# A change to a kernel

A Trainium2 kernel in Tile. Each change is traced through the code before it is run; then its result is given, and at the end why.

## The inputs

From the reference program:

~~~python
D_MODEL = 1024
BATCH = 1
SEQ = 512
DEPTH = 1
CHUNK = 64
LEFT_CHUNKS = 8
BAND = (LEFT_CHUNKS + 1) * CHUNK
N_HEADS = 8
HEAD_DIM = 64
ATTN_W = N_HEADS * HEAD_DIM
CONV_W = D_MODEL // 2
CONV_K = 3
MAX_REL_PAST = 256
NUM_REL = (CHUNK - 1) + MAX_REL_PAST + 1
PLE_DIM = 256
N_GROUPS = 4
EXPERTS_PER_GROUP = 8
N_EXPERTS = N_GROUPS * EXPERTS_PER_GROUP
TOP_K = 2
D_EXPERT = 512
BLK = 128
EPS = 1e-6
IN_WIDTHS = [ATTN_W, ATTN_W, ATTN_W, CONV_W, CONV_W, CONV_W, D_MODEL, D_MODEL]
IN_TOTAL = sum(IN_WIDTHS)
SPLITS = [int(v) for v in np.cumsum(IN_WIDTHS)[:-1]]
DEPTH_2 = 2
N_META = 16
N_A_LAYERS = DEPTH_2 // 2
N_B_LAYERS = DEPTH_2 - N_A_LAYERS
POOL_WINDOWS = (2, 4, 8, 16)
N_POOL_GROUPS = len(POOL_WINDOWS)
POOL_GROUP_DIM = D_MODEL // N_POOL_GROUPS
N_Q_HEADS = D_MODEL // HEAD_DIM
N_KV_HEADS = max(1, N_Q_HEADS // 8)
GROUP = N_Q_HEADS // N_KV_HEADS
ATTN_DIM = N_Q_HEADS * HEAD_DIM
KV_DIM = N_KV_HEADS * HEAD_DIM
WINDOW = 128
BLOCK = 128
N_BUCKETS = 32
def setup_inputs(seed=0):
    out = dict(first_inputs(seed))
    for name, value in second_inputs(seed + 1).items():
        if name != "x":
            out[name + "_2"] = value
    return out
def setup_inputs(seed=0):
    import zlib
    import numpy as np
    out = dict(_drawn_inputs(seed))
    spreads = {}
    factors = {'g_q': 6.283,
     'g_k': 4.637,
     'b_group': 41.143,
     'b_router': 3.684,
     'g_ple': 30.944,
     'b_ple_gate': 32.838,
     'b_k_2': 51.991,
     'b_q_2': 5.808,
     'sinks_2': 8.0}
    for name, (base, spread) in spreads.items():
        noise = np.random.default_rng([zlib.crc32(name.encode()), seed]).standard_normal(out[name].shape)
        drawn = base * np.exp(spread * noise) if base else spread * noise
        out[name] = __import__('jax').numpy.asarray(drawn.astype(out[name].dtype))
    for name, factor in factors.items():
        out[name] = (out[name] * factor).astype(out[name].dtype)
    return out
~~~

## The kernel

This version passes the check below. Parts that the changes do not touch are left out, as marked.

~~~python
import math
from collections import deque
from contextlib import ExitStack
import numpy as np
import concourse.bass as bass
import concourse.tile as tile
from concourse import mybir
from concourse.masks import make_identity
F32 = mybir.dt.float32
F32R = mybir.dt.float32r
F16 = mybir.dt.float16
BF16 = mybir.dt.bfloat16
I32 = mybir.dt.int32
AF = mybir.ActivationFunctionType
OP = mybir.AluOpType
AX = mybir.AxisListType
P = 128
D = 1024
S = 512
NT = S // P
KC = D // P
EPS = 1e-6
NEG = -1e30
N_META = 16
L2 = S + N_META
HALF = L2 // 2
D_FF = 2816
FC = D_FF // P
N_E = 32
U = 2048
SL = 64
WIDE = {"wide": 6, "wide2": 2}
TURN = 2
# ... lines 34 to 39 stand in the diff
def bcast(ap, n):
    return bass.AP(tensor=ap.tensor, offset=ap.offset, ap=[[0, n]] + [list(x) for x in ap.ap])
class Rows:
    def __init__(self, net, ats):
        self.net, self.nc, self.ats = net, net.nc, ats
    def choose(self, j):
        n = len(self.ats)
        if j == 0:
            self.one = self.net.picks.tile([P, NT, 2, SL], F32, tag="one", name="one", bufs=2)[:, :, :n]
        self.nc.vector.tensor_tensor(self.one[:, :, j], self.net.slot[:, None, :].to_broadcast([P, NT, SL]),
                                     self.ats[j][:, :, None].to_broadcast([P, NT, SL]), OP.is_equal)
    def gather(self, k0):
        n = len(self.ats)
        if k0 % 4 == 0:
            self.ps = self.net.tmp()[:, :4 * n * SL].rearrange("p (k a) -> p k a", k=4)
        for k in range(k0, k0 + 2):
            for t in range(NT):
                self.nc.tensor.matmul(self.ps[:, k % 4], self.net.n2[t][:, k * P:(k + 1) * P],
                                      self.one[:, t].rearrange("p j s -> p (j s)"), start=t == 0, stop=t == NT - 1)
    def split(self, k0):
        n = len(self.ats)
        if k0 == 0:
            self.x = self.net.pw.tile([P, 2, KC, 2 * SL], F32R, tag="xT", name="xT", bufs=2)[:, :n]
        x = self.x[:, :, k0:k0 + 4].rearrange("p j k a -> p k j a")
        self.net.split(x[:, :, :, :SL], x[:, :, :, SL:], self.ps.rearrange("p k (j s) -> p k j s", j=n))
class Block:
    def __init__(self, net, pool, rows, j, si, y2):
        self.net, self.nc, self.pool = net, net.nc, pool
        self.rows, self.j, self.si, self.y2 = rows, j, si, y2
        self.ps, self.sb, self.py = [None, None], [None, None], None
    def mm(self, i, k0, w, n=4):
        if k0 == 0:
            self.ps[i] = self.net.acc()
        for r in range(n):
            for k, x in enumerate(w(r)):
                kc = k0 + r
                self.nc.tensor.matmul(self.ps[i], self.rows.x[:, self.j, kc], x, start=kc + k == 0, stop=kc == KC - 1 and k == 1)
    def evac(self, i):
        sb = self.sb[i] = self.pool.tile([P, 4, P], F32, tag="gu", name="gu")
        self.nc.scalar.copy(sb.rearrange("q fc p -> q p fc"), self.ps[i].rearrange("q (p fc) -> q p fc", fc=4))
    def fold(self, i):
        if i == 0:
            self.pt = self.net.tmp()
        for fc in range(4):
            c0 = 256 * i + SL * fc
            self.nc.tensor.matmul(self.pt[:, c0:c0 + SL], self.sb[i][:, fc], self.net.sel, start=True, stop=True)
    def silu(self):
        self.hd = self.pool.tile([P, 256], F32, tag="hd", name="hd")
        self.nc.scalar.activation(self.hd, self.pt[:, 0:256], AF.Silu)
    def mult(self):
        self.nc.vector.tensor_tensor(self.hd, self.pt[:, 256:512], self.hd, OP.mult)
# ... lines 91 to 98 stand in the diff
                for k, x in enumerate(w(fc - f0, slice(512 * hf, 512 * hf + 512))):
                    self.nc.tensor.matmul(self.py[hf], self.hT[:, fc], x, start=fc + k == 0, stop=fc == 3 and k == 1)
    def add(self):
        self.ys = self.pool.tile([SL, D], F32, tag="ys", name="ys")
        for hf in range(2):
            y = self.ys[:, 512 * hf:512 * hf + 512]
            self.nc.scalar.copy(y, self.py[hf][SL:, :])
            self.nc.vector.tensor_tensor(y, self.py[hf][:SL, :], y, OP.add)
    def scatter(self):
        return self.nc.gpsimd.indirect_dma_start(
            out=self.y2, out_offset=bass.IndirectOffsetOnAxis(ap=self.si(), axis=0), in_=self.ys, in_offset=None,
            bounds_check=2 * S - 1, oob_is_err=False)
class Net:
    def __init__(self, ctx, tc, a):
        self.ctx, self.tc, self.nc, self.a = ctx, tc, tc.nc, a
        nc = self.nc
        pool = lambda name, bufs, **k: ctx.enter_context(tc.tile_pool(name=name, bufs=bufs, **k))
        self.const = pool("const", 1)
        self.small = pool("small", 4)
        self.ps = pool("ps", 1, space=bass.MemoryType.PSUM)
        self.dram = pool("scratch", 1, space=bass.MemoryType.DRAM)
        self.wp = pool("wp", 1)
        self.keep = pool("keep", 1, reuse_waits="tile")
        self.front = ExitStack()
        self.wide = self.front.enter_context(tc.tile_pool(name="wide", bufs=1, reuse_waits="tile"))
        self.n_ = 0
        self.wr, self.wn, self.raw_wide, self.cut_wide = 0, 0, (0,), (0,)
        c = self.const
        self.ident = c.tile([P, P], F32, name="ident")
        make_identity(nc, self.ident)
        self.mhalf = c.tile([P, 8], F32, name="mhalf")
        nc.gpsimd.memset(self.mhalf, -0.5)
        self.eps = c.tile([P, 8], F32, name="eps")
        nc.gpsimd.memset(self.eps, EPS)
        self.h = self.rows()
    def rows(self):
        x = []
        for _ in range(2):
            self.n_ += 1
            y = self.keep.tile([P, 2 * D], F32, tag="h", bufs=2, name=f"h{self.n_}")
            x += [y[:, :D], y[:, D:]]
        return x
    def acc(self, name="acc"):
        self.n_ += 1
        return self.ps.tile([P, 512], F32, tag="acc", bufs=6, name=f"{name}{self.n_}")
    def tmp(self, name="tmp"):
        self.n_ += 1
        return self.ps.tile([P, 512], F32, tag="tmp", bufs=2, name=f"{name}{self.n_}")
    def load(self, src, shape):
        ra, rb = shape
        assert ra * rb <= U
        self.n_ += 1
        at = self.raw_wide[self.wr % len(self.raw_wide)]
        if at == 1:
            raw = self.slab8()
        elif at == 2:
            raw = self.keep.tile([P, 4 * L2], F32, tag="y", bufs=2, name=f"raw{self.n_}")
        elif at == 3:
            raw = self.keep.tile([P, 2 * D], F32, tag="h", bufs=2, name=f"raw{self.n_}")
        else:
            raw = self.wp.tile([P, U], F32, tag="raw", bufs=2, name=f"raw{self.n_}")
        raw = raw[:, :ra * rb]
        self.wr += 1
        self.nc.sync.dma_start(raw.rearrange("p (a b) -> p a b", a=ra), src)
        step = min(ra, U // 2 // rb)
        return raw, shape, step, [None] * -(-ra // step)
    def slab8(self, tag="wide"):
        self.n_ += 1
        return self.wide.tile([P, U], F32, tag=tag, bufs=WIDE[tag], name=f"{tag}{self.n_}")
    def pair(self, tag="wide"):
        return [self.slab8(tag).bitcast(F32R).rearrange("p (a b) -> p a b", a=4) for _ in range(2)]
    def conv(self, w, i):
        raw, (ra, rb), step, parts = w
        k = min(step, ra - i * step)
        self.n_ += 1
        if self.cut_wide[self.wn % len(self.cut_wide)]:
            x = self.slab8("wide2").bitcast(F32R)
            t = [x[:, :U // 2], x[:, U // 2:]]
        else:
            t = [self.wp.tile([P, U // 2], F32R, tag=tag, bufs=4, name=f"{tag}{self.n_}") for tag in ("whi", "wlo")]
# ... lines 179 to 188 left out
    def parts(self, w):
        return lambda r, cs=slice(None): [x[:, r % w[2], cs] for x in w[3][r // w[2]]]
# ... lines 191 to 202 left out
    def rstd(self, ss, rows, n, eps=True, out=None):
        r = self.small.tile([P, 8], F32, tag="rstd", bufs=8, name="rstd")[:rows, :n] if out is None else out
# ... lines 205 to 213 left out
    def gain(self, pool, src, rows=P, tag="gain", bufs=2):
# ... lines 215 to 218 left out
    def to_feature(self, x, rows, to, col):
        nc = self.nc
        for q in range(2):
            ps = self.tmp()
# ... lines 223 to 227 left out
    def mixer(self):
        nc, tc, a = self.nc, self.tc, self.a
        nT2 = [self.pair() for _ in range(2)]
        nT = lambda kc, cs=slice(None): [x[:, kc % 4, cs] for x in nT2[kc // 4]]
# ... lines 232 to 234 left out
        with tc.tile_pool(name="mx_e", bufs=2, reuse_waits="tile") as pe:
# ... lines 236 to 238 left out
            gm = [self.acc() for _ in range(2)]
            for t in range(NT):
# ... lines 241 to 249 left out
                for hf in range(2):
                    cs = slice(512 * hf, 512 * hf + 512)
# ... lines 252 to 255 left out
        at = ExitStack()
# ... lines 257 to 275 left out
        def tok_group(c0, halves=None, first=None):
            ps = [self.acc() for _ in range(NT)]
            for u in range(2):
# ... lines 279 to 281 left out
                for j0 in range(0, 4, n):
                    for t in range(NT):
                        for j in range(j0, j0 + n):
                            kc = 4 * u + j
                            self.mm3(ps[t], nT(kc, slice(t * P, (t + 1) * P)), w(j), kc == 0, kc == KC - 1)
# ... lines 287 to 290 left out
        def qk(j, dst, ps):
            x4 = pa.tile([P, NT, S], F32, tag="PT", name="x4", bufs=1)
            out = []
            for t in range(NT):
# ... lines 295 to 303 left out
                def turn(t=t, x=x):
                    pst = self.tmp()
# ... lines 306 to 314 left out
        for t, ps in enumerate(tok_group(1024, ks)):
            nc.vector.tensor_tensor(vt[:, t], ps, bb[:, 2], OP.add)
        rel = a["rel1"]
        for h in range(8):
# ... lines 319 to 323 left out
            for t in range(NT):
                n = P * (t + 1)
                pss = self.tmp()
# ... lines 327 to 336 left out
                pst = self.tmp()
# ... lines 338 to 341 left out
            pso = self.tmp()
# ... lines 343 to 346 left out
        def feat_group(c0):
            w = self.weight(w_in[:, :, c0:c0 + 256], (8, 256))
            out = []
            for m in range(2):
                ps = self.acc()
                for kc in range(KC):
                    self.mm3(ps, w(kc, slice(m * P, (m + 1) * P)), nT(kc),
# ... lines 354 to 384 left out
        for g in range(4):
# ... lines 386 to 391 left out
            for nm, c0, bc in (("a", 3072, 24), ("c", 4096, 32)):
                w = self.weight(w_in[:, :, c0 + 256 * g:c0 + 256 * (g + 1)], (8, 256))
                for m in range(2):
                    ps = self.acc()
                    for kc in range(KC):
                        self.mm3(ps, w(kc, slice(m * P, (m + 1) * P)), nT(kc),
# ... lines 398 to 402 left out
            for nm, wsrc, src in (("a", w_pa, ya), ("c", w_pc, yc)):
                w = self.weight(wsrc[:, :, 256 * g:256 * (g + 1)], (4, 256))
                for m in range(2):
                    ps = self.acc()
                    for kc in range(4):
                        self.mm3(ps, w(kc, slice(m * P, (m + 1) * P)), [x[:, kc] for x in src],
# ... lines 409 to 413 left out
    def head(self):
# ... lines 415 to 418 left out
        ps = [self.acc() for _ in range(NT)]
# ... lines 420 to 441 left out
    def out_tile(self, t, k0, k1):
        if k0 == 0:
            self.po = self.acc()
# ... lines 445 to 453 left out
    def logit_rows(self, t):
        nT = self.nT[:, t % 2]
        for q in range(2):
            ps = self.tmp()
# ... lines 458 to 461 left out
    def logits(self, t):
        nT = self.nT[:, t % 2]
        ps = self.acc()
# ... lines 465 to 468 left out
    def logits_out(self, t):
        ps = self.acc()
# ... lines 471 to 486 left out
    def embed(self):
        for u in range(2):
            ps = self.acc().rearrange("p (k b) -> p k b", k=2)
# ... lines 490 to 495 left out
        for hf in range(2):
            for t in range(NT):
                ps = self.acc()
# ... lines 499 to 502 left out
    def warm(self, n):
        ps = self.acc()
# ... lines 505 to 510 left out
        before = pe.tile([P, P], BF16, name="before", bufs=1)
        nc.vector.tensor_scalar(before, iof, 0.0, None, op0=OP.is_gt)
        ones = pe.tile([P, P], BF16, name="ones", bufs=1)
        nc.vector.memset(ones, 1.0)
        slot = self.slot = pr.tile([P, SL], F32, name="slot", bufs=1)
        nc.gpsimd.iota(slot, pattern=[[1, SL]], base=1, channel_multiplier=0, allow_small_or_imprecise_dtypes=True)
# ... lines 517 to 519 left out
        tokv = self.tokv = pr.tile([P, 2, NT], F32, name="tokv", bufs=1)
        nc.gpsimd.iota(tokv, pattern=[[S, 2], [P, NT]], base=1, channel_multiplier=1,
                       allow_small_or_imprecise_dtypes=True)
        self.ones, self.before, self.rank = ones, before, rank
    def route(self):
        nc, pe, pr, lg, rank = self.nc, self.rt, self.pr, self.lg, self.rank
        ones, before, slot, tokv = self.ones, self.before, self.slot, self.tokv
        V, G = nc.vector, nc.gpsimd
        T = lambda shape, name: pe.tile([P] + shape, F32, name=name, bufs=1)
        bc = lambda x, n: x[:, :, None].to_broadcast([P, NT, n])
        gl, el = lg[:, :, 0:4], lg[:, :, 4:36]
        gm, w1_ = T([NT], "gm"), T([NT, 4], "w1_")
        em, g1, first = T([NT, N_E], "em"), T([NT, 4], "g1"), T([3, NT], "first")
        oh = self.oh = [pr.tile([P, NT, N_E], F32, name=f"oh{k}", bufs=1) for k in range(2)]
        top = [T([NT], "top0"), T([NT], "top1")]
        mem = pe.tile([P, NT, N_E], BF16, name="mem", bufs=1)
        def pick(ts):
            n = ts.stop - ts.start
            bc = lambda x, m: x[:, ts, None].to_broadcast([P, n, m])
            rk = lambda m: rank[:, None, :m].to_broadcast([P, n, m])
            def first_of(x, to, best, at, m):
                V.tensor_reduce(best[:, ts], x, AX.X, OP.max)
                yield
                if n == 1:
                    V.scalar_tensor_tensor(to, x, best[:, ts], rk(m), op0=OP.is_equal, op1=OP.mult)
                else:
                    V.tensor_tensor(to, x, bc(best, m), OP.is_equal)
                    yield
                    V.tensor_tensor(to, to, rk(m), OP.mult)
                yield
                V.tensor_reduce(at[:, ts], to, AX.X, OP.max)
                yield
                V.tensor_tensor(to, rk(m), bc(at, m), OP.is_equal)
                yield
            g, e = g1[:, ts], em[:, ts]
            yield from first_of(gl[:, ts], g, gm, first[:, 2], 4)
            V.tensor_scalar(g, g, -1.0, -NEG, op0=OP.add, op1=OP.mult)
            yield
            V.tensor_tensor(e.rearrange("p t (g e) -> p t g e", g=4), el[:, ts].rearrange("p t (g e) -> p t g e", g=4),
                            g[:, :, :, None].to_broadcast([P, n, 4, 8]), OP.add)
            yield
            for k in range(2):
                o = oh[k][:, ts]
                yield from first_of(e, o, top[k], first[:, k], N_E)
                if k == 0:
                    V.scalar_tensor_tensor(e, o, NEG, e, op0=OP.mult, op1=OP.add)
                    yield
            V.tensor_tensor(mem[:, ts], oh[0][:, ts], oh[1][:, ts], OP.add)
        chains = [pick(slice(0, 2)), pick(slice(2, 3)), pick(slice(3, 4))]
        def turns(n, k):
            for _ in range(n):
                for x in chains[:k]:
                    next(x, None)
        turns(3, 1)
        turns(10, 2)
        yield
        turns(20, 3)
        pps = self.tmp()
        pv = pps.rearrange("p (a b) -> p a b", b=N_E)
        for t in range(NT):
            for u in range(t + 1):
                nc.tensor.matmul(pv[:, t], before if u == t else ones, mem[:, u], start=u == 0, stop=u == t)
        for u in range(NT):
            nc.tensor.matmul(pv[:, NT], ones, mem[:, u], start=u == 0, stop=u == NT - 1)
        at = self.at = pr.tile([P, NT, N_E], F32, name="at", bufs=1)
        V.scalar_tensor_tensor(at, pv[:, 0:NT], 1.0, mem, op0=OP.add, op1=OP.mult)
        cnt = pe.tile([P, N_E], F32, name="cnt", bufs=1)
        V.tensor_copy(cnt, pv[:, NT])
        self.cnt = cnt
        yield
        vv = pe.tile([P, 2, NT, N_E], F16, name="vv", bufs=1)
        pos = []
        for k in range(2):
            t1 = pe.tile([P, NT, N_E], F32, tag="t1", name="t1")
            G.tensor_tensor(t1, at, oh[k], OP.mult)
            pos.append(T([NT], f"pos{k}"))
            V.tensor_reduce(pos[k], t1, AX.X, OP.add)
            G.tensor_tensor(vv[:, k], oh[k], bc(tokv[:, k], N_E), OP.mult)
        sm = [x.rearrange("p t e -> p (t e)").bitcast(F16).rearrange("p (t s) -> p t s", t=NT) for x in (em, t1)]
        for k in range(2):
            for t in range(NT):
                G.tensor_scalar(sm[k][:, t], slot, pos[k][:, t:t + 1], None, op0=OP.is_equal)
        yield
        ips = self.tmp()
        for k in range(2):
            for t in range(NT):
                nc.tensor.matmul(ips[:SL, :N_E], sm[k][:, t], vv[:, k, t], start=k + t == 0,
                                 stop=k == 1 and t == NT - 1)
        self.si = pr.tile([SL, N_E], I32, name="si", bufs=1)
        self.indices(pe, ips[:SL, :N_E], self.si, N_E)
        yield
        V.tensor_tensor(w1_, gl, bc(gm, 4), OP.subtract)
        nc.scalar.activation(w1_, w1_, AF.Exp)
        den = T([NT], "den")
        V.tensor_reduce(den, w1_, AX.X, OP.add)
        e2, w = T([NT], "e2"), self.w
        V.tensor_tensor(e2, top[1], top[0], OP.subtract)
        nc.scalar.activation(e2, e2, AF.Exp)
        dd = T([NT], "dd")
        V.scalar_tensor_tensor(dd, e2, 1.0, den, op0=OP.add, op1=OP.mult)
        V.reciprocal(w[0], dd)
        V.tensor_tensor(w[1], w[0], e2, OP.mult)
        yield
        ex = self.ex = pr.tile([P, N_E], F32, name="ex", bufs=1)
        ex2 = T([N_E], "ex2")
        G.tensor_scalar(ex, cnt, float(SL), None, op0=OP.is_gt)
        for b in range(2 * SL, S, SL):
            G.tensor_scalar(ex2, cnt, float(b), None, op0=OP.is_gt)
            G.tensor_tensor(ex, ex, ex2, OP.add)
        tot = T([1], "tot")
        V.tensor_reduce(tot, ex, AX.X, OP.add)
        self.toti = pr.tile([P, 1], I32, name="toti", bufs=1)
        V.tensor_copy(self.toti, tot)
    def indices(self, pool, v, si, n):
        V = self.nc.vector
        f = pool.tile([SL, N_E], F32, tag="ixf", name="ixf")[:, :n]
        V.tensor_scalar(f, v, 0.0, 4096.0, op0=OP.is_equal, op1=OP.mult)
        V.scalar_tensor_tensor(si, v, -1.0, f, op0=OP.add, op1=OP.add)
    def moe(self):
        nc, tc, a = self.nc, self.tc, self.a
        pr = self.picks = self.pr
        self.w = [self.const.tile([P, NT], F32, name=f"wch{k}") for k in range(2)]
        y2 = self.dram.tile([2 * S, D], F32, name="y2")
        sel = self.sel = pr.tile([P, SL], F32, name="sel")
        src = {"g": a["w1"], "u": a["w3"], "d": a["w2"]}
        raws, ready = deque(), deque()
        todo = deque(range(6 * N_E))
        def load():
            if todo:
                e, i = divmod(todo.popleft(), 6)
                nm, u = "gud"[i // 2], i % 2
                rows, cols = (KC, 512) if nm in "gu" else (4, D)
                v = src[nm][e].rearrange("(p k) n -> p k n", k=rows)
                raws.append(self.load(v[:, u * rows // 2:(u + 1) * rows // 2], (rows // 2, cols)))
        def conv(i=None):
            if i != 1:
                self.conv(raws[0], 0)
            if i != 0:
                w = raws.popleft()
                self.conv(w, 1)
                load()
                ready.append(self.parts(w))
        with tc.manual_schedule():
            self.route_consts()
            nc.vector.tensor_tensor(sel, self.ident[:, :SL], self.ident[:, SL:], OP.add)
            self.wr, self.wn, self.raw_wide, self.cut_wide = 0, 0, RAW_WIDE, CUT_WIDE
            self.out_tile(0, 0, KC)
            for _ in range(8):
                load()
            conv()
            self.out_tile(1, 0, KC)
            self.logit_rows(0)
            self.out_tile(2, 0, KC)
            self.logit_rows(1)
            self.logits(0)
            load()
            conv()
            self.out_tile(3, 0, KC)
            self.logits_out(0)
            self.logit_rows(2)
            self.logits(1)
            self.logits_out(1)
            self.logits(2)
            self.logits_out(2)
            self.logit_rows(3)
            route = self.route()
            next(route)
            self.logits(3)
            self.logits_out(3)
            self.warm(WARM_ROUTE)
            load()
            load()
            load()
            next(route)
            pairs = [Rows(self, [self.at[:, :, e + j] for j in range(2)]) for e in range(0, N_E, 2)]
            for x in pairs[:2]:
                for j in range(2):
                    x.choose(j)
            self.mx.close()
            es = ExitStack()
            pw = self.pw = es.enter_context(tc.tile_pool(name="moew", bufs=1, reuse_waits="tile"))
            conv()
            for k0 in (0, 4):
                pairs[0].gather(k0)
                pairs[0].gather(k0 + 2)
                pairs[0].split(k0)
        blk = [Block(self, pw, pairs[e // 2], e % 2, lambda e=e: self.si[:, e:e + 1], y2) for e in range(N_E)]
        scat = []
        def finish(b):
            b.add()
            st = b.scatter()
            for o in scat:
                tc.declare_no_dep(st.ins, o.ins, reason="each slot has a row of its own")
            scat.append(st)
        def expert(e):
            b = blk[e]
            nxt = pairs[e // 2 + 1] if e + 2 < N_E else None
            k0 = 4 * (e % 2)
            w = ready.popleft
            more = (lambda: next(route, None)) if e == 0 else (lambda: None)
            b.mm(0, 0, w())
            more()
            if e:
                conv()
            if e and e != TURN:
                finish(blk[e - 1])
# ... lines 726 to 731 stand in the diff
            conv()
            more()
            if e == N_E - 1:
                self.embed_load()
                self.h = self.rows()
                for t in range(NT):
                    nc.sync.dma_start(self.h[t], self.hd[t * P:(t + 1) * P])
                self.tail.st.tick(2)
            b.mm(1, 4, w())
# ... lines 741 to 754 stand in the diff
            if nxt:
                nxt.split(k0)
# ... lines 757 to 763 stand in the diff
            more()
        with tc.manual_schedule():
            for e in range(TURN):
                expert(e)
            finish(blk[TURN - 1])
        n_more = nc.values_load(self.toti[0:1, 0:1], min_val=0, max_val=15)
        with tc.If(n_more > 0):
            self.more_blocks(n_more, pw, y2)
        with tc.manual_schedule():
            for e in range(TURN, N_E):
                expert(e)
            self.wproj = [self.embed_weight(hf) for hf in range(2)]
            finish(blk[-1])
            y = [self.keep.tile([P, 4 * L2], F32, tag="y", bufs=2, name=f"proj{i}") for i in range(2)]
            proj = self.proj = [y[t // 2][:, D * (t % 2):D * (t % 2) + D] for t in range(NT)]
            self.embed()
        es.close()
        self.front.close()
        return y2, proj
    def more_blocks(self, n_more, pw, y2):
        nc, tc, a = self.nc, self.tc, self.a
        V = nc.vector
        es = ExitStack()
        pe = es.enter_context(tc.tile_pool(name="more", bufs=1, reuse_waits="tile"))
        T = lambda shape, name: pe.tile([P] + shape, F32, name=name)
        j = T([1], "mj")
        V.memset(j, 0.0)
        io = T([N_E], "mio")
        nc.gpsimd.iota(io, pattern=[[1, N_E]], base=0, channel_multiplier=0, allow_small_or_imprecise_dtypes=True)
        cum = T([N_E], "mcum")
        V.tensor_copy(cum[:, 0:1], self.ex[:, 0:1])
        for e in range(1, N_E):
            V.tensor_tensor(cum[:, e:e + 1], cum[:, e - 1:e], self.ex[:, e:e + 1], OP.add)
        with tc.For_i(0, n_more, 1):
            le, ej, oe, fb = T([N_E], "mle"), T([1], "mej"), T([N_E], "moe_"), T([1], "mfb")
            V.tensor_scalar(le, cum, j, None, op0=OP.is_le)
            V.tensor_reduce(ej, le, AX.X, OP.add)
            V.tensor_scalar(oe, io, ej, None, op0=OP.is_equal)
            V.tensor_tensor(le, cum, self.ex, OP.subtract)
            V.tensor_tensor(le, le, oe, OP.mult)
            V.tensor_reduce(fb, le, AX.X, OP.add)
            V.tensor_tensor(fb, j, fb, OP.subtract)
            V.tensor_scalar(fb, fb, float(SL), float(SL), op0=OP.mult, op1=OP.add)
            V.tensor_scalar(j, j, 1.0, None, op0=OP.add)
            eji = pe.tile([P, 1], I32, name="meji")
            V.tensor_copy(eji, ej)
            on, at, val = self.rt.tile([P, NT, N_E], F32, tag="t1", name="mon"), T([NT], "mat"), T([2, NT], "mval")
            one = oe[:, None, :].to_broadcast([P, NT, N_E])
            V.tensor_tensor(on, self.at, one, OP.mult)
            V.tensor_reduce(at, on, AX.X, OP.add)
            V.tensor_scalar(at, at, fb, None, op0=OP.subtract)
            for k in range(2):
                V.tensor_tensor(on, self.oh[k], one, OP.mult)
                V.tensor_reduce(val[:, k], on, AX.X, OP.add)
            V.tensor_tensor(val, val, self.tokv, OP.mult)
            V.tensor_tensor(val[:, 0], val[:, 0], val[:, 1], OP.add)
            si = pe.tile([SL, 1], I32, name="msi")
            x = Rows(self, [at])
            x.choose(0)
            b = Block(self, pw, x, 0, lambda: si[:, 0:1], y2)
            ips = self.tmp()
            for t in range(NT):
                nc.tensor.matmul(ips[:SL, 0:1], x.one[:, t, 0], val[:, 0, t:t + 1], start=t == 0, stop=t == NT - 1)
            self.indices(pe, ips[:SL, 0:1], si, 1)
            e = nc.values_load(eji[0:1, 0:1], engines=(mybir.EngineType.SP,), min_val=0, max_val=N_E - 1)
            def part(src):
                raw = pe.tile([P, 512], F32, tag="mraw", name="mraw")
                w = [pe.tile([P, 512], F32R, tag=f"mw{i}", name=f"mw{i}") for i in range(2)]
                nc.sync.dma_start(raw, src)
                self.split(w[0], w[1], raw)
                return w
            W = {"g": a["w1"], "u": a["w3"], "d": a["w2"]}
            for k0 in (0, 4):
                x.gather(k0)
                x.gather(k0 + 2)
                x.split(k0)
            for i, nm in enumerate("gu"):
                v = W[nm][bass.ds(e, 1)].rearrange("o (p kc) c -> p (o kc) c", kc=KC)
                for kc in range(KC):
                    w = part(v[:, kc])
# ... lines 844 to 850 left out
            for fc in range(4):
                w = [part(v[:, fc, 512 * hf:512 * hf + 512]) for hf in range(2)]
                b.down(fc, lambda r, cs: w[cs.start // 512], 1)
# ... lines 854 to 862 left out
class Clock:
    LAG, GRAIN = 0.14, 16
    def __init__(self):
        self.at, self.floor, self.cur = {}, 0.0, 0.0
        self.tiles, self.rings = {}, {}
    def reset(self):
        self.at, self.floor, self.cur = {}, 0.0, 0.0
# ... lines 870 to 874 left out
    def add(self, t, bufs=None):
# ... lines 876 to 879 left out
        if bufs is not None:
# ... lines 881 to 884 left out
        self.tiles[t.name] = np.full((2, n // self.GRAIN + 1), free)
# ... lines 886 to 894 left out
        at = np.array([x.offset % row if row > 1 else 0])
# ... lines 896 to 911 left out
    def start(self, eng, ins, outs):
        return self.first(eng, *[[p for p in map(self.part, x) if p is not None] for x in (ins, outs)])
    def op(self, eng, dur, ins, outs, late=0.0, chain=False):
        ins, outs = [[p for p in map(self.part, x) if p is not None] for x in (ins, outs)]
        t = self.first(eng, ins, [] if chain else outs)
        self.at[eng] = end = t + dur
# ... lines 918 to 951 left out
class Engine:
    def __init__(self, real, name, clock):
        self.real, self.name, self.clock, self.ident = real, name, clock, None
    def __getattr__(self, m):
        f = getattr(self.real, m)
        def call(*a, **k):
            if self.ident is not None and k.get("start", True) and a[0].shape[0] == P and a[0].shape[-1] >= P:
# ... lines 959 to 963 left out
    def warm(self, a):
        c, ident = self.clock, self.ident
        wait = c.start("tensor", a[1:], []) - c.start("tensor", [], a[:1])
        if wait > IDLE:
            out = a[0][:, :P]
            for _ in range(int(WARM * wait / 0.107)):
# ... lines 970 to 973 left out
        self.real, self.bufs, self.clock = real, bufs, clock
    def tile(self, *a, bufs=None, **k):
        bufs = bufs or self.bufs
# ... lines 977 to 986 left out
class Stream:
    RING, RAW = 4, 2
    def __init__(self, net, nc, clock):
        self.net, self.nc, self.pool, self.clock = net, nc, net.wp, clock
        self.units, self.order = [], []
        self.raw, self.left, self.live, self.ready = {}, {}, {}, {}
        self.todo = deque()
        self.n_load = self.n_conv = self.n_take = self.n_free = self.low = 0
    def unit(self, src, ra, rb, by="row", fix=None):
        n = -(-ra * rb // (U // 2))
        cut = []
        for i in range(n):
            if by == "row":
                k = -(-ra // n)
                cut.append((slice(i * k, min(ra, (i + 1) * k)), slice(0, rb)))
            else:
                k = rb // n
                cut.append((slice(0, ra), slice(i * k, (i + 1) * k)))
# ... lines 1005 to 1023 left out
    def tick(self, n=1):
        for _ in range(n):
# ... lines 1026 to 1030 left out
    def fill(self):
        c = self.clock
        while self.todo:
            eng, key, _ = self.todo[0]
# ... lines 1035 to 1047 left out
        at = [rs.start] if self.units[u][3] else None
# ... lines 1049 to 1073 left out
    def take(self, n):
        out = []
        for _ in range(n):
# ... lines 1077 to 1081 left out
    def free(self, parts):
        for p in parts:
            assert self.live.pop(self.n_free) is p
            self.n_free += 1
        self.pump()
class Rest:
    def __init__(self, net, out):
        self.net, self.tc, self.a, self.out = net, net.tc, net.a, out
# ... lines 1090 to 1095 left out
        self.rings, self.n_acc, self.held = {}, 0, None
        self.st = Stream(net, self.nc, self.clock)
        self.halves = [slice(0, 256), slice(256, L2)]
# ... lines 1099 to 1125 left out
    def turn(self):
        if self.st.low:
            self.st.fill()
        while self.sides and min(self.sides)[0] <= self.clock.now and (
                self.held is None or self.n_acc - self.held <= 4):
# ... lines 1131 to 1135 left out
    def main(self, *gens):
        for g in gens:
            self.clock.cur = self.clock.now
            for _ in g:
                self.turn()
    def until(self, *what):
        while not all(k in self.done for k in what):
# ... lines 1143 to 1161 left out
    def acc(self):
        place = self.claim("acc", 6)
        self.n_acc += 1
        return self.net.acc(), place.append
    def tmp(self):
        place = self.claim("tmp", 2)
        return self.net.tmp(), place.append
    def main_acc(self):
        if self.held is None:
            self.held = self.n_acc
        ps, place = self.acc()
# ... lines 1173 to 1176 left out
    def tile(self, tag, bufs, shape, dt=F32):
        self.n_ += 1
        return self.pool.tile(shape, dt, tag=tag, bufs=bufs, name=f"{tag}_{self.n_}")
# ... lines 1180 to 1207 left out
    def post_add(self, parts, rows, hs, g, done=None, ends=()):
        V = self.V
        sums = [self.square(x, rows) if s is None else s for _, x, s in parts]
# ... lines 1211 to 1215 left out
        for cs, x, _ in parts:
            V.scalar_tensor_tensor(x, x, r, g[:rows, cs], op0=OP.mult, op1=OP.mult)
            V.tensor_tensor(hs[:rows, cs], x, hs[:rows, cs], OP.add)
            if done is not None:
# ... lines 1220 to 1223 left out
    def pre(self, tile, g):
        hs, rows, col = tile
# ... lines 1226 to 1234 left out
        for q in range(2):
            yield from self.room("tmp", 2)
            v, end = self.tmp()
# ... lines 1238 to 1244 left out
            if g is None:
# ... lines 1246 to 1272 left out
    def combine(self, y2):
# ... lines 1274 to 1279 left out
        for t in range(NT):
# ... lines 1281 to 1283 left out
            for q in range(2):
                cs = slice(512 * q, 512 * q + 512)
# ... lines 1286 to 1292 left out
    def features(self, t):
        h = self.net.h[t]
        s = self.square(h, P)
        for q in range(2):
            yield from self.room("tmp", 2)
            v, end = self.tmp()
# ... lines 1299 to 1305 left out
        self.net.rstd(s, P, 1, out=self.rg[:, t:t + 1])
        self.mark(("n", t))
        yield
    def gate(self, then):
        for hf in range(2):
            self.until(("n", 0))
            w = []
            for ts in ((0,), (1,), (2, 3)) if hf == 0 else ((0,), (1,), (2,), (3,)):
                self.until(*[("n", t) for t in ts])
                self.held = self.n_acc
                banks = [self.acc() for _ in ts]
                for kc in range(KC):
                    if len(w) <= kc // 2:
                        w += self.st.take(1)
                    for t, (ps, _) in zip(ts, banks):
# ... lines 1321 to 1330 left out
    def gate_out(self, t, hf, ps, end):
        cs = slice(512 * hf, 512 * hf + 512)
# ... lines 1333 to 1363 left out
    def bands(self):
        own, other = [self.tile("kt", 2, [P, L2]) for _ in range(2)]
# ... lines 1366 to 1370 left out
    def pool_tile(self, tile, prev, before, gains):
        nc, V = self.nc, self.V
        hs, rows, col = tile
        if rows == P and self.proj is not None:
            yield ("h", col // P, 1)
        yield ("begun",)
        if before is not None:
# ... lines 1378 to 1381 left out
        keep = self.slab()[:rows]
# ... lines 1383 to 1390 left out
        if prev is not None:
# ... lines 1392 to 1394 left out
        for q in range(2):
            yield from self.room("tmp", 2)
            ps, end = self.tmp()
            for j in range(4):
                kc = 4 * q + j
                g = kc // 2
                ks = slice(kc * P, (kc + 1) * P)
# ... lines 1402 to 1413 left out
        for q in range(2):
            yield from self.room("acc", 6)
            ps, end = self.acc()
# ... lines 1417 to 1422 left out
            parts.append((slice(512 * q, 512 * q + 512), ps[:rows], None))
        self.mark(("c", col))
        yield
        yield from self.post_add(parts, rows, hs, gains[0], ends=ends)
        yield from self.pre(tile, gains[1])
        self.mark(("f0", col))
# ... lines 1429 to 1432 left out
    def up(self, f0, f1, cols, act):
        for f in range(f0, f1):
# ... lines 1435 to 1440 left out
            for cs in cols:
# ... lines 1442 to 1444 left out
                for w in (wg, wu):
                    pss.append(self.acc())
                    yield from self.chain(pss[-1][0][:, :n], [([x[:, kc] for x in w], [x[:, kc, cs] for x in self.x])
                                                              for kc in range(KC)])
                if cs is cols[-1]:
# ... lines 1450 to 1472 left out
    def plan_down(self, lay, f0, f1):
        wdn = self.a["w_down"][lay].rearrange("(fc p) n -> p fc n", p=P)
        for dq in range(4):
            self.st.add(self.st.unit(wdn[:, f0:f1, 256 * dq:256 * dq + 256], f1 - f0, 256, "col"))
    def down(self, f0, f1, cols, act, yT, first):
        for c in range(KC):
            w, = self.st.take(1)
            for cs in cols:
                ps = self.main_acc()[:, :cs.stop - cs.start]
                for f in range(f0, f1):
                    self.reach(act, f, cs)
                    self.mm3(ps, [x[:, f - f0] for x in w], [x[:, cs] for x in act[f]], f == f0, f == f1 - 1)
                    yield
                if cs is cols[-1]:
                    self.st.free([w])
                y = yT[c // 4].rearrange("p (a b) -> p a b", a=4)[:, c % 4, cs]
                if first:
                    self.nc.scalar.copy(y, ps)
                else:
                    self.V.tensor_tensor(y, ps, y, OP.add)
                self.held = None
    def plan_down_tokens(self, lay, f0, f1):
        wdn = self.a["w_down"][lay].rearrange("(fc p) n -> p fc n", p=P)
        for hf in range(2):
            for u in range(f0, f1, 4):
                v = min(u + 4, f1)
                self.st.add(self.st.unit(wdn[:, u:v, 512 * hf:512 * hf + 512], v - u, 512))
    def down_tokens(self, f0, f1, act, yt, first, last):
        for hf in range(2):
            cs = slice(512 * hf, 512 * hf + 512)
            nh = (f1 - f0) // 2
            by_tile = last is not None and hf == 1
            ps = {} if by_tile else {t: self.main_acc() for t in range(NT)}
            def step(t, i, w):
                for k in range(2):
                    f = f0 + 2 * i + k
                    ts = slice(t * P, (t + 1) * P)
                    self.reach(act, f, ts)
                    self.mm3(ps[t], [x[:, ts] for x in act[f]], [x[:, k] for x in w],
                             f == f0, f == f1 - 1)
            def end(t):
# ... lines 1514 to 1520 left out
                if last is not None:
# ... lines 1522 to 1540 left out
    def to_window(self, tile, yT, g):
        hs, rows, col = tile
        parts, ends = [], []
        for q in range(2):
            yield from self.room("acc", 6)
            ps, end = self.acc()
# ... lines 1547 to 1550 left out
            parts.append((slice(512 * q, 512 * q + 512), ps[:rows], None))
        yield
        yield from self.post_add(parts, rows, hs, g, ends=ends)
# ... lines 1554 to 1574 left out
    def window_consts(self):
        nc, a = self.nc, self.a
        self.kT = [self.tile("kt", 2, [P, L2]) for _ in range(2)]
# ... lines 1578 to 1594 left out
    def kv(self, cs, tiles):
# ... lines 1596 to 1598 left out
        for nm in range(2):
# ... lines 1600 to 1606 left out
            else:
                for g in range(2):
                    gs = slice(64 * g, 64 * g + 64)
# ... lines 1610 to 1615 left out
        for t, col, rows in tiles:
            ps, end = self.tmp()
# ... lines 1618 to 1624 left out
    def q(self, half):
        cs = slice(256 * half, 256 * half + 256)
# ... lines 1627 to 1639 left out
    def heads(self, t, hq, d):
# ... lines 1641 to 1643 left out
        k0 = n - P
        g = hq // 2
        hs = slice(4 * hq + d, 4 * hq + 4, 2)
# ... lines 1647 to 1654 left out
        yield from self.room("acc", 6)
        ps, end = self.acc()
# ... lines 1657 to 1685 left out
        yield from self.room("tmp", 2)
        ps, end = self.tmp()
# ... lines 1688 to 1700 left out
        yield from self.room("acc", 6)
        ps, end = self.acc()
        vp = self.vt[NT] if t == 0 else self.vt[t - 1]
        gs = slice(64 * g, 64 * g + 64)
# ... lines 1705 to 1717 left out
    def o_proj(self, ts, bo, then):
        ss, mix = {}, None
        for hf in range(2):
            cs = slice(512 * hf, 512 * hf + 512)
            w = self.st.take(4)
            for t in ts:
                self.until(*[("a", t, i, d) for i in range(4) for d in range(2)])
                if mix is None:
# ... lines 1726 to 1740 left out
    def plan(self):
        self.plan_rows(self.a["w_ple_gate"], self.scaled("gp"))
        for lay, plan_down in ((0, self.plan_down), (1, self.plan_down_tokens)):
# ... lines 1744 to 1746 left out
            for f0, f1 in self.groups:
                for f in range(f0, f1, 2):
                    self.plan_up(lay, f)
                plan_down(lay, f0, f1)
# ... lines 1751 to 1757 left out
    def run(self, y2, proj):
        nc, a, net, st = self.nc, self.a, self.net, self.st
# ... lines 1760 to 1763 left out
        for nm, bufs in (("ps", 1), ("small", 4), ("keep", 1), ("wp", 1)):
# ... lines 1765 to 1772 left out
        H, Q, F = self.halves, [slice(0, 256), slice(256, S)], [slice(0, S)]
        self.state, self.proj = {}, proj
        g = []
        def begin():
            yield ("pool",)
            self.means = [self.tile("big", 2, [P, D], F32R) for _ in range(2)]
# ... lines 1779 to 1784 left out
        if y2 is not None:
# ... lines 1786 to 1794 left out
        if y2 is not None:
            self.main(self.gate(then))
        else:
            self.mark(("y", 1))
            for _ in range(2):
# ... lines 1800 to 1803 left out
        self.until(("f0", 0), ("f0", P))
# ... lines 1805 to 1807 left out
        self.until(("f0", 2 * P), ("f0", 3 * P), ("f0", S))
# ... lines 1809 to 1811 left out
        yT = [self.ybuf() for _ in range(2)]
        self.main(self.down(0, 8, H, act, yT, True))
        act = {}
        self.main(self.up(8, 16, H, act), self.down(8, 16, H, act, yT, False))
        act = {}
        self.main(self.up(16, 22, H, act), self.down(16, 22, H[1:], act, yT, False))
# ... lines 1818 to 1820 left out
        self.main(self.down(16, 22, H[:1], act, yT, False))
# ... lines 1822 to 1825 left out
        self.oT = [self.act4() for _ in range(2)]
        self.scores = [x[:, i] for x in [self.big().rearrange("p (a k b) -> p a k b", a=2, k=2) for _ in range(2)]
# ... lines 1828 to 1830 left out
        rows = [(t, P * t, P) for t in range(NT)] + [(NT, S, N_META)]
        self.main(self.kv(H[1], rows[2:]))
        for _ in range(4):
# ... lines 1834 to 1837 left out
        def after(t, m, s0, s1):
            yield from self.post_add([(slice(0, 512), m[:, :512], s0), (slice(512, D), m[:, 512:], s1)], P,
# ... lines 1840 to 1849 left out
        yt = [self.ybuf() for _ in range(2)]
# ... lines 1851 to 1855 left out
        def last(t, y, hf):
            cs = slice(512 * hf, 512 * hf + 512)
            ss[t, hf] = self.square(y[:, cs], P)
            if hf:
                rows = slice(t * P, (t + 1) * P)
                self.side(self.post_add([(slice(0, 512), y[:, :512], ss[t, 0]), (slice(512, D), y[:, 512:], ss[t, 1])],
# ... lines 1862 to 1913 left out
        net = Net(ctx, tc, a)
        net.mixer()
        net.head()
        net.tail = Rest(net, out)
        net.tail.gp = net.const.tile([P, KC], F32, name="gplec")
# ... lines 1919 to 1932 left out
~~~

## The check

Each version is built for the chip and then run in the instruction-level simulator with its race detector on. The run must end, and the outputs must be finite and agree with the reference within bounds. A version can fail by a data race, a semaphore race, a deadlock, NaN or inf, wrong values, a read of memory that it has not written, or a refusal by the build. The simulator fills memory that was never written with NaN and refuses most reads of bytes that still belong to an earlier tile. Tile gives a tile its slot at its first write; tiles of one tag take their slots in the order in which the code first writes them, while other ready work may be reordered; a deadlock over slots is found when the kernel is built. The race detector takes semaphore waits and drains, with what follows from them, as order. Queue order serves between TensorE's matmuls and transposes, except in the row-tile case below; on another engine it does not order a compute instruction's write after an earlier compute instruction's read, whatever the distance. It also counts as data races, when nothing orders them, two engines on one PSUM bank and 32-partition quadrant, reads included; two matmuls from different row tiles of one tiling mode into one bank and quadrant; and two Pool instructions in which different Q7 cores both read or both write the same 16 partitions, the cores being counted from each operand's start partition. A wait on an engine's compute instruction covers its earlier compute instructions. Most reads of SBUF or PSUM bytes last written under another tensor's name are refused, padding included.

## Change 1, to the kernel above

~~~diff
--- before.py
+++ after.py
@@ -34,6 +34,7 @@
 AHEAD, LOW, HURRY = 0.5, 2, 3.0
 WARM_ROUTE = 48
 WARM_FIRST = 22
+BUSY = 0
 IDLE, WARM = 0.5, 0.5
 RAW_WIDE = (1, 1, 1, 1, 0, 0, 2, 2, 3, 3, 1, 1)
 CUT_WIDE = (1, 1, 0, 0, 0, 0)
@@ -91,8 +92,12 @@
     def hid_split(self):
         self.hT = self.pool.tile([P, 4, 2 * SL], F32R, tag="hT", name="hT")
         self.net.split(self.hT[:, :, :SL], self.hT[:, :, SL:], self.hd.rearrange("p (a b) -> p a b", a=4))
+    def busy(self, n, w):
+        self.py = [self.net.acc() for _ in range(2)]
+        for i in range(n):
+            self.nc.tensor.matmul(self.py[i % 2], self.rows.x[:, self.j, 0], w(0, slice(0, 512))[0], start=True, stop=True)
     def down(self, f0, w, n=2):
-        if f0 == 0:
+        if self.py is None:
             self.py = [self.net.acc() for _ in range(2)]
         for fc in range(f0, f0 + n):
             for hf in range(2):
@@ -726,6 +731,8 @@
             b.mm(0, 4, w())
             conv()
             b.evac(0)
+            if nxt:
+                nxt.gather(k0)
             b.mm(1, 0, w())
             b.fold(0)
             conv()
@@ -741,14 +748,12 @@
             b.evac(1)
             b.silu()
             if nxt:
-                nxt.gather(k0)
+                nxt.gather(k0 + 2)
             b.fold(1)
             b.mult()
             if e + 1 < N_E:
                 conv(0)
             b.hid_split()
-            if nxt:
-                nxt.gather(k0 + 2)
             more()
             if e + 1 < N_E:
                 conv(1)
@@ -757,7 +762,9 @@
             if k0 and e + 3 < N_E:
                 for j in range(2):
                     pairs[e // 2 + 2].choose(j)
-            b.down(0, w())
+            wd = w()
+            b.busy(BUSY, wd)
+            b.down(0, wd)
             if e + 1 < N_E:
                 conv()
             b.down(2, w())
~~~

### Trace

1. The hunks in order.
 - Constants: `BUSY = 0` is new.
 - `Block`: a new `busy` sets `self.py` from two "acc" tiles and runs `n` matmuls. `down` now allocates when `self.py is None` instead of when `f0 == 0`.
 - `expert`, first: `nxt.gather(k0)` moves up to just after `b.evac(0)`, before `b.mm(1, 0, w())` and `b.fold(0)` (tag "tmp", 2 bufs).
 - `expert`, second: `nxt.gather(k0 + 2)` moves from after `hid_split` to between `b.silu()` and `b.fold(1)`.
 - `expert`, third: `wd = w()`, then `b.busy(BUSY, wd)`, then `b.down(0, wd)`.

2. `busy` with n = 0. `range(0)` is empty, so no matmul is emitted and the weight lambda is not called. Two "acc" handles are made where `down(0)` made them before, with no other `acc()` between. Each slot is taken at the first write, in `down`. Does `down(2, ...)` allocate afresh? No, `py` is a list by then. In `more_blocks` a new `Block` starts with `self.py` as None through `__init__`, so `b.down(0, ..., 1)` allocates and fc = 1..3 reuse it. These hunks close.

3. Order of the weights. `w = ready.popleft` is called for mm(0,0), mm(0,4), mm(1,0), mm(1,4), down 0 and down 2, as before; `wd` only names the fifth. The moved gathers pop nothing. Closed.

4. Operands of the earlier gather. It reads `net.n2` and `self.one`. For e = 0, `nxt` is pairs[1], chosen through `for x in pairs[:2]` before the expert. For e = 2, pairs[2] was chosen at the end of e = 1 (`k0 and e + 3 < N_E`). The last gathers, e = 28 and 29, read pairs[15], chosen at e = 27 since 30 < 32. At e = 30 `nxt` is None. Every mask is written before its use in code order. Closed.

5. The "tmp" tag: `tag="tmp", bufs=2`. Normal trip, e = 5: `gather(4)` writes tile G and `fold(0)` writes tile F (`self.pt`). G ends at `split(4)`, F at `mult` after `fold(1)`. Two live tiles fit two slots. At e = 6, both had their last reads earlier in code order. Closed for trips without a third tile.

6. Does e = 0 bring a third tile? Count the yields of `route`. The first `next(route)` in `moe` stops after `turns(10, 2)`. The second makes `pps`, `at` and `cnt` and stops. In expert 0 the first `more()`, after mm(0,0), makes `vv` and `sm` and stops. The second `more()`, after fold(0) and two `conv()`, begins with `ips = self.tmp()` and its eight matmuls. So a third "tmp" tile is first written there.

7. Order before the change: fold(0) writes F; the second `more()` writes `ips`, which `self.indices(pe, ips[:SL, :N_E], ...)` reads at once and thereby ends; then `gather(0)` writes G in that freed slot while F stays open. Never more than two are live.

8. Order after the change: `gather(0)` writes G, k = 0 and 1 only; `fold(0)` writes F, columns 0:256; then `ips` wants a slot. What can release one?
 - G: it still awaits `gather(2)`, since `if k0 % 4 == 0` reuses `self.ps`, and then `split(0)`, its only reader, near the end of the expert.
 - F: it still awaits `silu`, `fold(1)` into columns 256:512 and `mult`.
 All of these stand behind `more()` in the code. `pps` and the tiles of pairs[0] are already finished, so they hold nothing, but two live tiles fill both slots.

9. Follow the wait. The first `ips` matmul is on TensorE and waits for the release of G or F. G needs `gather(2)` and F needs `fold(1)`, both TensorE matmuls placed after it. The Trainium skill (tensor engine page) states that MATMULs start and complete in program order; only LDWEIGHTS is pulled ahead. In code order, therefore, the `ips` matmul waits for matmuls queued behind it: a cycle.

10. Could a reorder break it? `fold(1)` and `mult` do not read `ips`, so a free scheduler could place them first. But experts 0 and 1 are emitted under `with tc.manual_schedule():`, whose name and use with hand-interleaved steps indicate emission in the written order. Its implementation is not printed, so some doubt remains. A slot cycle of this kind is found when the kernel is built.

11. Remaining places. The third and fourth `more()` calls make no "tmp" tile: one computes `w1_`, `e2` and `w`, the other `ex` and `toti`. At e = 31 the block with `embed_load` has no gather beside it. In `more_blocks` the gathers and `ips` are untouched, and all tmp tiles of e = 1 are finished before it. No new operand is illegal: the moved matmuls write PSUM from SBUF as before.

12. Weighing. The `py` and `busy` hunks close by step 2. The one fault is in expert 0: G and F hold both "tmp" slots when `ips` asks for one, and both are released only through later TensorE work. With the manual schedule keeping code order, this is certain and met at the build, before any value is computed. The forecast is a deadlock over slots.

Verdict before the run: it deadlocks (chance of passing: 7 in 100).

### Result

The version deadlocked.

~~~text
DeadlockException: Deadlock detected!
Tile tmp324_3195 (needed by I-3196, InstMatmult from kernel.py::611) is waiting for a slot of tag 'tmp' of pool 'ps' (bufs=2); all of that tag's slots are held by tmp315_3152, tmp317_3170.
Tile raw329_3253 (needed by I-3254, InstDMACopy from kernel.py::167) is waiting for a slot of tag 'y' of pool 'keep' (bufs=2); all of that tag's slots are held by raw263_2682, raw264_2684.
If the tiles on a line above must be live at the same time, raise bufs= for their tag or give some of them another tag.
  line 1936, in kernel: with tile.TileContext(nc) as tc:
~~~

## Trying a fix

Step 8 found it: `tmp315_3152` and `tmp317_3170` are its G and F, and `tmp324_3195` is `ips`, whose first matmul is I-3196. The `raw329_3253` line likely follows from the stall. Expert 0 alone must keep `gather(0)` behind the second `more()`.

~~~diff
--- before.py
+++ after.py
@@ -732,5 +732,5 @@
             conv()
             b.evac(0)
-            if nxt:
+            if nxt and e:
                 nxt.gather(k0)
             b.mm(1, 0, w())
@@ -749,4 +749,6 @@
             b.silu()
             if nxt:
+                if e == 0:
+                    nxt.gather(k0)
                 nxt.gather(k0 + 2)
             b.fold(1)
~~~

In expert 0 `ips` takes the slot beside F and is read before `gather(0)` opens G, so two "tmp" tiles are live at most. Experts 1 to 29 keep the early gathers with two live tiles and no third. The count of slots and the operands stay as they were. What remains is a fault in the `raw` tag 'y' line that is independent of the stall, which the unchanged order of `conv()` and loads makes unlikely. Chance of passing: 92 in 100.

The patched version passed the check.

The pass confirms that the slot cycle in expert 0 is gone and that the `raw` line of the message went with it. The patched version was not run on a chip. The patch cures the fault and gives up only expert 0's early `gather(0)`. Moving the second `more()` ahead of the early gather would also put `gather(0)` behind it, and might serve as well (not run). With `BUSY = 0` this run emits none of the matmuls of `busy`.

## Why change 1 failed

The rule that decides is that, under `manual_schedule`, a tile waiting for a slot must not stand, on its own engine, ahead of the work that releases every holder. It follows from `bufs=2` for tag "tmp", from the order of first writes in the check's text, and from the written order that `manual_schedule` keeps on TensorE. Before the change `gather(0)` came after the second `more()`, so `ips` met `self.pt` alone and had a free slot.

On a chip. The build stops while the instructions are being ordered, so no program exists and nothing reaches a chip.

The trace in hindsight. The forecast was right. Steps 6 to 9 decided it, and they hold: the fourth `next` on `route` falls in the second `more()` of expert 0. Step 10 rested on `manual_schedule`, whose implementation is not printed; the deadlock settles that no reordering rescued the build. The closing of the `py` and `busy` hunks in step 2 is borne out by the pass of the patched version, for `BUSY = 0` only and not tested alone.

To carry over. When a tile's first write is moved earlier in hand-interleaved code under `manual_schedule`, count the live tiles of its tag at every point passed, including those made inside a generator resumed there, and check, wherever a new tile finds all slots held, that at least one holder's release needs no work that stands behind the waiting instruction on its own engine or waits for it.
